# A change to a kernel

A Trainium2 kernel in Tile for eight cores. Each change is traced through the code before it is run; then its result is given, and at the end why.

## The inputs

From the reference program:

~~~python
D_MODEL = 1024
BATCH = 1
SEQ = 1024
DEPTH = 1
D_MIX = D_MODEL
ATTN_WIDTH = D_MIX // 2
HEAD_DIM = 64
N_HEADS = ATTN_WIDTH // HEAD_DIM
CONV_WIDTH = D_MIX - ATTN_WIDTH
CONV_GROUPS = CONV_WIDTH // HEAD_DIM
CONV_K = 31
D_IN = 3 * ATTN_WIDTH + N_HEADS + 2 * CONV_WIDTH
D_FF = int(math.ceil((8 * D_MODEL / 3) / 256) * 256)
Q_BLOCK = 128
N_MOD = 6
EPS = 1e-6
kernel_name = "fox_conformer_hymba_adaln_trunk"
_drawn_inputs = setup_float32
def setup_float32(seed: int = 0) -> dict:
    key = jax.random.key(0)
    ks = jax.random.split(key, 24)
    f32 = jnp.float32
    L, D = DEPTH, D_MODEL
    def nrm(k, shape, s):
        return jax.random.normal(k, shape, f32) * s
    x = jax.random.normal(ks[0], (BATCH, SEQ, D), f32)
    c = jax.random.normal(ks[1], (BATCH, D), f32)
    w_in = jnp.concatenate([
        nrm(ks[2], (L, D, 3 * ATTN_WIDTH), D ** -0.5),
        nrm(ks[3], (L, D, N_HEADS), 0.5 * D ** -0.5),
        nrm(ks[4], (L, D, 2 * CONV_WIDTH), D ** -0.5),
    ], axis=-1)
    b_f = 2.5 + 0.5 * jax.random.normal(ks[5], (L, N_HEADS), f32)
    conv_w = nrm(ks[6], (L, CONV_K, CONV_WIDTH), CONV_K ** -0.5)
    conv_b = nrm(ks[7], (L, CONV_WIDTH), 0.01)
    conv_ln_g = 1.0 + nrm(ks[8], (L, CONV_WIDTH), 0.05)
    conv_ln_b = nrm(ks[9], (L, CONV_WIDTH), 0.01)
    w_o = nrm(ks[10], (L, D_MIX, D), D_MIX ** -0.5)
    w_ffn_in = nrm(ks[11], (L, D, 2 * D_FF), D ** -0.5)
    w_ffn_out = nrm(ks[12], (L, D_FF, D), D_FF ** -0.5)
    mix_pre_g = 1.0 + nrm(ks[13], (L, D), 0.05)
    mix_post_g = 1.0 + nrm(ks[14], (L, D), 0.05)
    ffn_pre_g = 1.0 + nrm(ks[15], (L, D), 0.05)
    ffn_post_g = 1.0 + nrm(ks[16], (L, D), 0.05)
    ada_w = nrm(ks[17], (L, D, N_MOD * D), 0.5 * D ** -0.5)
    ada_b = nrm(ks[18], (L, N_MOD * D), 0.01)
    return {"x": x, "c": c, "w_in": w_in, "b_f": b_f, "conv_w": conv_w, "conv_b": conv_b,
            "conv_ln_g": conv_ln_g, "conv_ln_b": conv_ln_b, "w_o": w_o,
            "w_ffn_in": w_ffn_in, "w_ffn_out": w_ffn_out,
            "mix_pre_g": mix_pre_g, "mix_post_g": mix_post_g,
            "ffn_pre_g": ffn_pre_g, "ffn_post_g": ffn_post_g,
            "ada_w": ada_w, "ada_b": ada_b}
def setup_float32(seed=0):
    import zlib
    import numpy as np
    out = dict(_drawn_inputs(seed))
    spreads = {}
    factors = {'conv_b': 8.0,
     'conv_ln_g': 3.939,
     'conv_ln_b': 34.732,
     'mix_pre_g': 3.01,
     'mix_post_g': 3.767,
     'ffn_pre_g': 2.845,
     'ffn_post_g': 4.234,
     'ada_b': 3.682}
    for name, (base, spread) in spreads.items():
        noise = np.random.default_rng([zlib.crc32(name.encode()), seed]).standard_normal(out[name].shape)
        drawn = base * np.exp(spread * noise) if base else spread * noise
        out[name] = __import__('jax').numpy.asarray(drawn.astype(out[name].dtype))
    for name, factor in factors.items():
        out[name] = (out[name] * factor).astype(out[name].dtype)
    return out
def setup_inputs():
    return {k: jnp.asarray(v).astype(jnp.bfloat16) for k, v in setup_float32(0).items()}
~~~

## The kernel

This version passes the check below. Parts that the changes do not touch are left out, as marked.

~~~python
from concourse import mybir
import concourse.bass as bass
from concourse.libnrt import CoreAddress, get_dma_mask_from_physical, logical_to_physical_core_id
BF = mybir.dt.bfloat16
F32 = mybir.dt.float32
I32 = mybir.dt.int32
ALU = mybir.AluOpType
ACTF = mybir.ActivationFunctionType
AX = mybir.AxisListType
EPS = 1e-6
NEG = -1e30
SH8 = ("core_a", "core_b", "hbm")
POOL = mybir.EngineType.Pool
SP = mybir.EngineType.SP
PE = mybir.EngineType.PE
DVE = mybir.EngineType.DVE
ACT = mybir.EngineType.Activation
def input_shard_spec():
    return {
        "c": (None, SH8),
        "ada_w": (None, SH8, None),
        "conv_w": (None, None, SH8),
        "conv_b": (None, SH8),
        "b_f": (None, SH8),
    }
def peer(arm, src, dst):
    base = arm.logical - arm.logical % 8
    me = logical_to_physical_core_id(base + src, arm.node_id_4)
    to = logical_to_physical_core_id(base + dst, arm.node_id_4)
    a = CoreAddress.from_physical(to)
    return a.pnc, a.rid, get_dma_mask_from_physical(me, to)
class Region:
    def __init__(self, ap):
# ... lines 34 to 51 left out
        self.fp32 = "32" in str(ap.dtype)
    def meets(self, o):
        if self.psum:
            return True
        if not (self.p0 < o.p1 and o.p0 < self.p1 and self.f0 < o.f1 and o.f0 < self.f1):
            return False
        step = self.step or o.step
        if step and all(x.step in (0, step) and x.f0 % step + x.run <= step for x in (self, o)):
            if all(x.step or x.f1 - x.f0 == x.run for x in (self, o)):
                a, b = self.f0 % step, o.f0 % step
                return a < b + o.run and b < a + self.run
        return True
class Unit:
    def __init__(self, eng, i):
        self.eng, self.i = eng, i
        self.fns, self.reads, self.writes = [], [], []
        self.dur = 0.0
        self.lat = 0.0
        self.deps = {}
        self.users = []
        self.dma = 0.0
# ... lines 73 to 77 left out
class Engine:
    def __init__(self, plan, key, obj):
        self._plan, self._key, self._obj = plan, key, obj
    def __getattr__(self, method):
        def call(*args, **kw):
            return self._plan.op(self._key, self._obj, method, args, kw)
        return call
class Plan:
    def __init__(self, nc):
        self.nc = nc
        self.units, self.open = [], None
        self.pe = Engine(self, "pe", nc.tensor)
        self.act = Engine(self, "act", nc.scalar)
        self.dve = Engine(self, "dve", nc.vector)
        self.pool = Engine(self, "pool", nc.gpsimd)
        self.access = {}
        self.slots, self.tags = {}, {}
        self.boost = 0.0
    def unit(self, eng=None):
        plan = self
        class Ctx:
            def __enter__(self):
                plan.open = Unit(eng, len(plan.units))
                return plan.open
            def __exit__(self, *exc):
                u, plan.open = plan.open, None
                plan.add(u)
        return Ctx()
    def op(self, key, obj, method, args, kw):
        is_ap = lambda a: hasattr(a, "ap") and hasattr(a, "tensor")
        outs_, ins_ = [], []
# ... lines 109 to 115 left out
        assert u.eng in (None, key)
        u.eng = key
# ... lines 118 to 126 left out
        return u
    def cost(self, key, method, w, r, kw, args):
        n = w[0].n
        if method in ("tensor_reduce", "reduce_max", "bn_stats"):
# ... lines 131 to 148 left out
        return 0.065 + n * per + (0.065 if small else 0)
    def load(self, fn, writes, dur, after=(), issue=0.42):
        u = Unit("sp", len(self.units))
        u.fns.append(fn)
        u.writes = [Region(a) for a in writes]
        u.dur, u.dma, u.lat = issue, dur, 0.0
        self.add(u)
        for a in after:
            u.deps[a] = True
        return u
    def send(self, fn, reads, writes, dur, hold=0.1):
        u = Unit("pool", len(self.units))
        u.fns.append(fn)
        u.reads = [Region(a) for a in reads]
        u.writes = [Region(a) for a in writes]
        u.dur, u.dma, u.lat = hold, dur, 0.0
        self.add(u)
        return u
    def add(self, u):
# ... lines 168 to 170 left out
        for r, write in [(x, False) for x in u.reads] + [(x, True) for x in u.writes]:
            for (o, ou, owrite) in self.access.get(r.name, []):
# ... lines 173 to 175 left out
                if clash and r.meets(o):
                    raw = owrite and not write or ou.eng in ("sp",) or bool(ou.dma)
                    same = ou.eng == u.eng
                    wait = not same or (raw and u.eng != "pe")
                    u.deps[ou] = u.deps.get(ou, False) or wait
        for r, write in [(x, False) for x in u.reads] + [(x, True) for x in u.writes]:
            if r.name not in self.access:
# ... lines 183 to 190 left out
            self.access[r.name].append((r, u, write))
    def named(self, ap, tag, bufs):
        seen = self.tags.setdefault(tag, [])
        name = ap.tensor.name
        if len(seen) >= bufs:
            self.slots[name] = seen[-bufs]
        seen.append(name)
    def after(self, u, first):
        u.deps.setdefault(first, False)
    def run(self, filler, banks=7):
# ... lines 201 to 216 left out
        while ready:
            best = {}
            for u in ready:
                if u.eng == "sp" and u is not sp_next[0]:
                    continue
                if len(u.banks) > len(bank_free):
                    continue
                send = u.eng == "pool" and u.dma
                t = max([free["trigger" if send else u.eng]] + [d.done if full else d.start + d.dur for d, full in u.deps.items()])
                if u.banks:
                    t = max(t, sorted(bank_free)[len(u.banks) - 1])
                best.setdefault(u.eng, []).append((t, u))
            assert best, "no instruction can go next"
            pick = None
            for eng, c in best.items():
                t0 = min(t for t, _ in c)
                t, u = max(((t, u) for t, u in c if t <= t0 + 0.03), key=lambda x: (x[1].prio, -x[1].i))
                if pick is None or t < pick[0]:
                    pick = (t, u)
# ... lines 236 to 238 left out
            end = t + u.dur
            if u.eng == "pool":
                free["trigger"] = max(free["trigger"], t) + (u.dur if u.dma else 0.06)
                free["pool"] = max(free["pool"], free["trigger"] if u.dma else end)
            else:
                free[u.eng] = end
            if u.dma:
                s = t + (u.dur + 0.65 if u.eng == "sp" else 0.45)
                at = s
                s = max([at] + [b for a, b in wire if a <= at])
                wire.append((at, s + u.dma))
                u.done = s + u.dma + (0.95 if u.eng == "sp" else 0.35)
            else:
                u.done = end + u.lat
            if u.eng == "sp":
                sp_next.pop(0)
            for b in u.banks:
                bank_free.remove(min(bank_free))
                held[b] = True
            for n in {x.name for x in u.reads + u.writes}:
                remaining[n].discard(u)
                if not remaining[n] and n in held:
                    del held[n]
                    bank_free.append(max(x.done for (_, x, _) in self.access[n]))
# ... lines 263 to 267 left out
        assert len(out) == len(us), "some instructions were never ready"
        out.sort(key=lambda u: (u.start, u.i))
        self.out = out
        clock = None
        for u in out:
            if u.eng == "pe":
                if clock is not None and u.start - clock > 0.3:
                    for _ in range(int((u.start - clock) * 2.1)):
                        filler()
# ... lines 277 to 279 left out
def kernel(tc, ins, outs):
    nc = tc.nc
    G = [list(range(8))]
    out = outs[0][0]
    x = ins["x"][0]
    w_in = ins["w_in"][0]
    with (
        tc.sbuf_pool(name="main", bufs=1) as mp,
        tc.psum_pool(name="ps", bufs=8) as pp,
        tc.manual_schedule(engines={PE, DVE, ACT, POOL, SP}),
    ):
        P = Plan(nc)
        V, A, GP, TE = P.dve, P.act, P.pool, P.pe
        def bank(name, shape=None, dt=F32):
            return pp.tile(shape or [128, 512], dt, name=name, tag="b")
        def T(name, shape, dt=F32, **kw):
            t = mp.tile(shape, dt, name=name, **kw)
            P.named(t[:], kw.get("tag", name), kw.get("bufs", 1))
            return t
        ident = T("ident", [128, 128], BF)
        maskn = T("maskn", [128, 128], BF)
        maskt = T("maskt", [128, 128], BF)
        tri = T("tri", [128, 128])
        onesf = T("onesf", [128, 128])
        fold = [T(f"fold{b}", [128, 128]) for b in range(2)]
        zb = T("zb", [128, 128], BF)
        wfi = T("wfi", [128, 8, 2, 1408], BF)
# ... lines 307 to 310 left out
        RB = T("RB", [128, 8, 64], BF)
        rbs = T("rbs", [128, 64], BF)
        dg = T("dg", [64, 64], BF)
        ND = (2, 4)
# ... lines 315 to 317 left out
        XT = [T(f"XT{b}", [128, 8, 8, 64], BF) for b in range(2)]
        OT = [T(f"OT{b}", [128, 2, 8, 256], BF) for b in range(2)]
# ... lines 320 to 325 left out
        FC = [T(f"FC{b}", [64, 8, 64], BF) for b in range(2)]
        FA = [T(f"FA{b}", [64, 8, 64], BF) for b in range(2)]
        h2 = [T(f"h2{b}", [128, 2, 8, 64], BF) for b in range(2)]
        act = [T(f"act{b}", [128, 2, 11, 64], BF) for b in range(2)]
        actR = [T(f"actR{b}", [128, 11, 64], BF) for b in range(2)]
        xo = T("xo", [128, 1024], BF, tag="xa0")
        xn = T("xn", [128, 1024], BF, tag="xa1")
        xts = T("xts", [128, 2, 8, 64], BF, tag="xa2")
        ada = T("ada", [128, 6144], BF)
        win = T("win", [128, 8, 321], BF)
        ccol = T("ccol", [128, 1], BF)
        vA = T("vA", [56, 128], BF)
        vB = T("vB", [32, 128], BF)
        vTA = T("vTA", [128, 56])
        vTB = T("vTB", [128, 32])
        cw = T("cw", [16, 128], BF)
        cbr = T("cbr", [128, 64], BF)
        bfc = T("bfc", [128, 1], BF)
        qa = T("qa", [68, 1024], BF)
        ka = T("ka", [68, 1024], BF)
        va = T("va", [128, 8, 65], BF)
        dW = T("dW", [128, 16, 64], BF)
        id2 = T("id2", [128, 64], BF)
        w2 = T("w2", [128, 16])
        onesr = T("onesr", [128, 128], BF)
        U = [T(f"U{b}", [128, 544], BF) for b in range(2)]
        lf = T("lf", [128, 8])
        before = T("before", [128, 8, 8])
        sc = [T(f"sc{b}", [64, 8, 64], BF) for b in range(2)]
        sa = [T(f"sa{b}", [64, 8, 64], BF) for b in range(2)]
        dma = nc.sync.dma_start
        nc.scalar.preload_act_table_set("natural_log_exp_and_others")
        nc.scalar.dma_start(out=ccol[:], in_=ins["c"][:, :].rearrange("o p -> p o"))
        nc.scalar.dma_start(out=ada[:, 0:1024], in_=ins["ada_w"][0][:, 0:1024])
        pid = nc.sync.partition_id()
        SYNC = mybir.DependencyInfo(mybir.DependencyClass.Sync, mybir.DependencyReason.DATA)
        def load(out_, in_, behind=None, slow=1.0, **kw):
            n = 1
            for k in out_.shape:
                n *= k
            def issue():
                d = dma(out=out_, in_=in_)
                if behind is not None:
                    tc.add_manual_dep(d.ins, behind.ret.ins.name, SYNC, reason="load order")
                return d
            return P.load(issue, [out_], n * 2 / 330e3 * slow, after=[behind] if behind else [], **kw)
        P.load(lambda: None, [ccol[:]], 0.06, issue=0.0)
        P.load(lambda: None, [ada[:, 0:1024]], 0.79, issue=0.0)
        for b in range(2):
            load(xo[64 * b : 64 * b + 64, :], x[bass.ds(pid * 64 + 512 * b, 64), :], issue=0.6)
        load(ada[:, 1024:2048], ins["ada_w"][0][:, 1024:2048])
        def vload(t, name, r, n):
            load(t[r : r + n, :], ins[name][:, :].rearrange("o (r c) -> (o r) c", c=128))
        vload(vA, "ada_b", 8, 48)
        vload(vA, "mix_pre_g", 0, 8)
        wv = w_in[:, 0:1536].rearrange("(k p) (g c) -> p k g c", p=128, c=512)
        wg = w_in[:, 1544:2568].rearrange("(k p) (g c) -> p k g c", p=128, c=512)
        def load_qkv(g, behind=None):
            load(win[:, :, 64 * g : 64 * g + 64], wv[:, :, g, bass.ds(pid * 64, 64)], behind, slow=1.83)
        load_qkv(0)
        load_qkv(1)
        queue = []
        def bulk(out_, in_):
            queue.append(load(out_, in_, queue[-2]))
        def later_loads(after):
            load_qkv(2, after)
            load(
                win[:, :, 192:193],
                w_in[:, 1536:1544].rearrange("(k p) c -> p k c", p=128)[:, :, bass.ds(pid, 1)],
                slow=70,
            )
            for g in range(2):
                load(win[:, :, 193 + 64 * g : 257 + 64 * g], wg[:, :, g, bass.ds(pid * 64, 64)], slow=1.83)
            load(bfc[:], ins["b_f"][:, :].partition_broadcast(128)[:, 0, :], slow=70)
            load(cw[0:16, 0:64], ins["conv_w"][0][0:31:2, :])
            load(cw[0:15, 64:128], ins["conv_w"][0][1:31:2, :])
            load(cbr[0:1], ins["conv_b"][:, :])
        def bulk_loads():
            for c0 in range(2048, 6144, 2048):
# ... lines 405 to 414 left out
            for h in range(2):
                load(xr[0][64 * h : 64 * h + 64, :], x[bass.ds(pid * 64, 64), 512 * h : 512 * h + 512])
            for q in range(4):
                load(
                    xr[1][32 * q : 32 * q + 32, :].rearrange("p (s j) -> p s j", s=2),
                    x[bass.ds(pid * 64 + 512, 64), 256 * q : 256 * q + 256].rearrange("(s t) j -> t s j", s=2),
                )
            par = pid % 2
            wfv = ins["w_ffn_in"][0].rearrange("(k p) (g h c) -> p k g h c", p=128, g=2, h=2)
            for f0, n in groups:
                for g in range(2):
                    for kq in range(2):
                        bulk(
                            wfi[:, 4 * kq : 4 * kq + 4, g, f0 * 128 : (f0 + n) * 128],
                            wfv[:, 4 * kq : 4 * kq + 4, g, bass.ds(par, 1), f0 * 128 : (f0 + n) * 128],
                        )
        wof = {}
        def bulk_out():
            wov = ins["w_ffn_out"][0].rearrange("(h k p) d -> p h k d", p=128, h=2)
            par = pid % 2
            wfa = T("wfa", [128, 6, 1024], BF, tag="ada")
            wfb = T("wfb", [128, 6, 1024], BF, tag="wo")
            spots = [(wfo, i) for i in range(10)] + [(t, i) for t in (wfa, wfb) for i in range(6)]
            for f, spot in zip([*range(0, 8), *range(11, 19), *range(8, 11), *range(19, 22)], spots):
                wof[f] = spot
            for f in (0, 2, 4, 6, 11, 13, 15, 17, 8, 10, 19, 21):
                m = 2 if f not in (10, 21) else 1
                t, i = wof[f]
                bulk(t[:, i : i + m], wov[:, bass.ds(1 - par if f >= 11 else par, 1), f % 11 : f % 11 + m, :])
        groups = [(0, 4), (4, 4), (8, 3)]
        def sel(o, i, op, fill, pat, cm_, base=0):
            GP.affine_select(
                out=o, in_=i, compare_op=op, fill=fill, base=base, pattern=pat, channel_multiplier=cm_
            )
        half = T("half", [128, 1])
        GP.memset(cw[:], 0.0)
        GP.memset(cbr[:], 0.0)
        V.memset(half[:], -0.5)
        ln2 = T("ln2", [64, 1])
        V.memset(ln2[:], 0.6931471805599453)
        V.memset(zb[:], 0.0)
        onesr_set = V.memset(onesr[:], 1.0)
        V.memset(onesf[:], 1.0)
        def rsqrt(v, name):
            P, n = v.shape
            r = T(name + "_r", [P, n], tag="rsr", bufs=4)
            GP.tensor_tensor(r[:], v[:], half[0:P].to_broadcast([P, n]), ALU.pow)
            return r
        sel(ident[:], zb[:], ALU.not_equal, 1.0, [[-1, 128]], 1)
        ss = T("ss", [128, 2])
        v0 = T("v0", [128, 1])
        ce = T("ce", [128, 1])
        cact = T("cact", [128, 1], BF)
        A.activation(ce[:], ccol[:], ACTF.Exp, scale=-1.0)
        V.tensor_scalar(ce[:], ce[:], 1.0, None, ALU.add)
        V.reciprocal(ce[:], ce[:])
        V.tensor_tensor(cact[:], ce[:], ccol[:], ALU.mult)
        ms_copies = []
        lns = []
        def mod_partial(c0, n, name, late=()):
            p = bank(name + "p", [128, 32])
            for j0 in range(0, n, 8):
                with P.unit() as u:
                    for j in range(j0, j0 + 8):
                        TE.matmul(
                            p[:, j : j + 1],
                            ada[:, (c0 + j) * 128 : (c0 + j + 1) * 128],
                            cact[:],
                            start=True,
                            stop=True,
                        )
                for o in late:
# ... lines 487 to 489 left out
            return s
        shared = [RB, M1, M2, *XT, *FC, *FA, *h2, *actR, *OT]
        with tc.collective(replica_groups=G, shared_outs=[t[:] for t in shared], sems=25) as cc:
            def bc(i, dst, src, wire, **kw):
                def issue():
                    inc = cc.remote_dma_broadcast_einops(dst, src, remote_sem=cc.sems[i], **kw)
                    cc.wait_inc(cc.sems[i], inc, acquire=[dst])
                return P.send(issue, [src], [dst], wire)
            def swap(i, dst, src):
                def issue():
                    for arm in tc.SwitchCoreId([POOL]):
                        pnc, rid, mask = peer(arm, arm.logical % 8, arm.logical % 8 ^ 1)
                        cc.remote_dma(
                            dst, src, remote_sem=cc.sems[i], pid=pnc, routing_id=rid, dma_engine_mask=mask
                        )
                        cc.wait_inc(cc.sems[i], mask.bit_count(), acquire=[dst])
                P.send(issue, [src], [dst], 0.3, hold=0.35)
            AGP = "R p k t -> S p k R t"
            P.boost = 20.0
            squares = lambda r: (
                A.activation(xn[r, 0:512], xo[r, 0:512], ACTF.Square, scale=1.0 / 32, accum_out=ss[r, 0:1]),
                V.scalar_tensor_tensor(
# ... lines 512 to 517 left out
            for g in range(2):
                px = bank("xtr", [128, 4, 64], BF)
                with P.unit():
                    for k in range(4):
                        kk = 4 * g + k
                        TE.transpose(px[:, k, :], xo[0:64, 128 * kk : 128 * kk + 128], ident[0:64, 0:64])
                if g:
                    V.tensor_copy(xts[:, 0, 4:8], px[:])
# ... lines 526 to 530 left out
            vp = bank("vp", [128, 56], BF)
            TE.transpose(vp[:], vA[:], ident[0:56, 0:56])
            rx = T("rx", [128, 1])
            def token_scale(r):
                V.scalar_tensor_tensor(v0[r], ss[r, 0:1], EPS, ss[r, 1:2], ALU.add, ALU.add)
                GP.tensor_tensor(rx[r], v0[r], half[r], ALU.pow)
            token_scale(top)
            V.tensor_scalar(dg[:], ident[0:64, 0:64], rx[top, 0:1], None, ALU.mult)
            prb = bank("prb", [128, 64])
            TE.matmul(prb[:], onesr[0:64, :], dg[:], start=True, stop=True)
            sent = V.tensor_copy(rbs[:], prb[:])
            rb_send = bc(21, RB[:], rbs[:], 0.36, repeat="R p t -> S p R t")
# ... lines 543 to 557 left out
            P.boost = 0.0
            def evac_mod(eng, dst, src, a, s):
                if eng is A:
                    return eng.activation(dst, src, ACTF.Identity, scale=a, bias=s)
                else:
                    return eng.tensor_scalar(dst, src, a, s, ALU.mult, ALU.add)
            warm = bank("warm")
            def filler():
                nc.tensor.matmul(
                    warm[:], zb[:], zb[:].unsqueeze(1).to_broadcast([128, 4, 128]), start=True, stop=True
                )
            pts = [bank("xtp", [128, 4, 64], BF) for _ in range(2)]
            for k in range(8):
                TE.transpose(pts[k // 4][:, k % 4], xn[low, 128 * k : 128 * k + 128], ident[low, low])
            def norm_0(k):
                X = XT[0][:].rearrange("p k r t -> p k (r t)")
                if k % 2 == 0:
                    rb = RB[:].rearrange("p r t -> p (r t)").unsqueeze(1).to_broadcast([128, 2, 512])
                    V.tensor_tensor(X[:, k : k + 2], X[:, k : k + 2], rb, ALU.mult)
                evac_mod(A if k in (1, 3, 5) else V, X[:, k], X[:, k], a1[:, k : k + 1], mod[:, k : k + 1])
# ... lines 578 to 592 left out
            for b in range(2):
                GP.memset(U[b][64:128, 541:544], 0.0)
            sel(tri[:], onesf[:], ALU.is_ge, 0.0, [[1, 128]], -1)
            sel(
                before[:],
# ... lines 598 to 616 left out
            def conv_weights():
                wp = bank("wp", [128, 16], BF)
                P.after(TE.transpose(wp[:], cw[:], ident[0:16, 0:16]), H[0].uv)
                V.tensor_scalar(w2[:], wp[:], 0.5, None, ALU.mult)
                GP.tensor_tensor(
                    dW[:],
                    id2[:].unsqueeze(1).to_broadcast([128, 16, 64]),
                    w2[:].unsqueeze(2).to_broadcast([128, 16, 64]),
                    ALU.mult,
                )
            class Half:
                pass
            H = [Half(), Half()]
            def half_slices(hf):
                return slice(512 * hf, 512 * hf + 512), slice(4 * hf, 4 * hf + 4)
# ... lines 632 to 658 left out
            def proj_qk(hf, ks):
                h = H[hf]
                if ks[0] == 0:
                    h.X = XT[hf][:].rearrange("p k r t -> p k (r t)")
                    h.pqk = bank("pqk")
                with P.unit() as h.uqk:
                    for k in ks:
                        TE.matmul(h.pqk[:], win[:, k, 0:128], h.X[:, k, :], start=k == 0, stop=k == 7)
            def proj_g(hf, ks):
                h = H[hf]
                if ks[0] == 0:
                    h.pg = bank("pg")
                with P.unit():
                    for k in ks:
                        TE.matmul(h.pg[:], win[:, k, 193:321], h.X[:, k, :], start=k == 0, stop=k == 7)
            def qk_out(hf):
                hs, _ = half_slices(hf)
                pqk = H[hf].pqk
                A.activation(qa[0:64, hs], pqk[0:64], ACTF.Copy, scale=0.125)
                V.tensor_copy(ka[0:64, hs], pqk[64:128])
# ... lines 679 to 704 left out
            def aug(hf, cols, dst, name):
                hs, _ = half_slices(hf)
                p = bank(name)
                with P.unit():
                  for t in range(4):
                    TE.matmul(
                        p[64:68, 128 * t : 128 * t + 128], cols[:, t, :], ident[:], start=True, stop=True
                    )
                A.copy(dst[64:68, hs], p[64:68, :])
            def tanh_tables():
                with P.unit("act") as u:
                    u.fns.append(lambda: nc.scalar.preload_act_table_set("exp_and_others"))
                    u.dur = 1.3
                for o in lns:
                    P.after(u, o)
                H[1].tables = u
# ... lines 721 to 733 left out
            def gate3(hf):
                if hf == 0:
                    V.tensor_tensor(U[0][0:64, 30:542], H[0].sg[:], H[0].pg[0:64], ALU.mult)
                else:
                    V.scalar_tensor_tensor(U[1][0:64, 30:542], H[1].sg[:], 1.0, H[1].pg[0:64], ALU.add, ALU.mult)
                if hf == 1:
                    V.tensor_copy(U[1][0:64, 0:30], U[0][0:64, 512:542])
                GP.tensor_copy(U[hf][64:128, 0:541], U[hf][0:64, 1:542])
# ... lines 742 to 762 left out
            def negmax(hf):
                nm = H[hf].nm
                qau = T("qau", [128, 4, 4], BF, bufs=2)
                GP.memset(qau[:, :, 0:2], 1.0)
                nv = nm[:, :, 0]
                if hf == 1:
                    V.tensor_tensor(nv, nm[:, :, 0], nm[:, :, 1], ALU.max)
                V.tensor_scalar(qau[:, :, 2], nv, -1.0, None, ALU.mult)
                V.scalar_tensor_tensor(qau[:, :, 3], nv, -1.0, qau[:, :, 2], ALU.mult, ALU.subtract)
                H[hf].qau = qau
# ... lines 773 to 795 left out
            def conv(hf, ts):
# ... lines 797 to 799 left out
                for t in ts:
                    with P.unit():
                        for p in range(16):
                            TE.matmul(
                                pcv[:, t, :],
                                U[hf][:, 128 * t + 2 * p : 128 * t + 2 * p + 128],
                                dW[:, p, :],
                                start=p == 0,
                                stop=False,
                            )
                        TE.matmul(pcv[:, t, :], onesr[:], cbr[:], start=False, stop=True)
            def conv_send(hf):
                pcv = H[hf].pcv
                sv = sc[hf][:].rearrange("p (b a) c -> p a b c", a=2)
                for a in range(2):
                    A.copy(sv[:, a], pcv[64 * a : 64 * a + 64])
                bc(4 + hf, FC[hf][:], sc[hf][:], 0.18, rearrange="R p S f -> S p R f")
            def pv_mm(hf):
                PT = H[hf].PT
                po = bank("po", [128, 4, 65])
                for t in range(4):
                    i = 4 * hf + t
                    with P.unit():
                        for j in range(i + 1):
                            TE.matmul(
                                po[:, t, :],
                                PT[j][:, 128 * t : 128 * t + 128],
# ... lines 827 to 831 left out
            def pv_send(hf):
                po = H[hf].po
                rc = T("rc", [128, 4], bufs=2)
                V.reciprocal(rc[:], po[:, :, 64])
                sv = sa[hf][:].rearrange("p (b a) c -> p a b c", a=2)
# ... lines 837 to 845 left out
            def mod2_send():
                ms2 = mod_partial(16, 32, "ms2", late=lns)
                bc(3, M2[:], ms2[:], 0.36, repeat="R p f -> S p R f")
            def mod2():
                vpb = bank("vpb", [128, 32], BF)
                TE.transpose(vpb[:], vB[:], ident[0:32, 0:32])
                V.tensor_copy(vTB[:], vpb[:])
                V.tensor_scalar(vTB[:, 24:32], vTB[:, 24:32], 0.5, None, ALU.mult)
            def mod2_recv():
                V.tensor_reduce(mod[:, 16:48], M2[:].rearrange("p r f -> p f r"), AX.X, ALU.add)
                V.tensor_tensor(mod[:, 16:48], mod[:, 16:48], vTA[:, 24:56], ALU.add)
                V.scalar_tensor_tensor(a2[:], mod[:, 32:40], 1.0, vTB[:, 0:8], ALU.add, ALU.mult)
                V.tensor_tensor(gg[:, 0:8], mod[:, 16:24], vTB[:, 8:16], ALU.mult)
                V.tensor_tensor(gg[:, 8:16], mod[:, 40:48], vTB[:, 16:24], ALU.mult)
            def gate_row(gi, rows):
# ... lines 861 to 863 left out
                for b, nd in enumerate(ND):
                    m, n = 128 // nd, 8 // nd
                    pr_ = bank("prow")
                    with P.unit():
                        for d in range(nd):
                            for j in range(n):
                                TE.matmul(
                                    pr_[m * d : m * d + m, 128 * j : 128 * j + 128],
                                    grep[:, 64 * (n * d + j) : 64 * (n * d + j) + m],
                                    ident[:],
                                    start=True,
                                    stop=True,
                                    **({"tile_position": (0, m * d)} if b else {}),
                                )
                    A.copy(rows[b][:], pr_[:, 0 : 128 * n])
            B = [Half(), Half()]
            def ln(b):
                F = FC[b][:].rearrange("p r c -> p (r c)")
                st = T("st", [64, 6])
                mv = T("mv", [64, 2])
                V.bn_stats(st[:], F)
                V.bn_aggr(mv[:], st[:])
                lv = T("lv", [64, 1])
                V.tensor_scalar(lv[:], mv[:, 1:2], EPS, None, ALU.add)
                lr = rsqrt(lv, "ln")
                cn = T("cn", [64, 512], BF)
                V.tensor_scalar(cn[:], F, mv[:, 0:1], lr[:, 0:1], ALU.subtract, ALU.mult)
                B[b].cn = cn
            def silu_t(b):
                pf = bank("pfc", [128, 4, 64], BF)
                for j in range(4):
                    TE.transpose(pf[:, j, :], B[b].cn[:, 128 * j : 128 * j + 128], ident[0:64, 0:64])
                B[b].pf = pf
            def silu(b):
                th = T("th", [128, 4, 64])
                zh = T("zh", [128, 4, 64])
                wide = [128, 4, 64]
                V.tensor_tensor(
                    zh[:], B[b].pf[:], vTB[:, 24:28].unsqueeze(2).to_broadcast(wide), ALU.mult
                )
                V.tensor_tensor(zh[:], zh[:], vTB[:, 28:32].unsqueeze(2).to_broadcast(wide), ALU.add)
                P.after(A.activation(th[:], zh[:], ACTF.Tanh), H[1].tables)
                Ft = T("Ft", [128, 8, 64], BF, bufs=2)
                V.scalar_tensor_tensor(Ft[:, 4:8], th[:], 1.0, zh[:], ALU.add, ALU.mult)
                B[b].Ft = Ft
            def attn_t(b):
                F = FA[b][:].rearrange("p r c -> p (r c)")
                pf = bank("pfa", [128, 4, 64], BF)
                for j in range(4):
                    TE.transpose(pf[:, j, :], F[:, 128 * j : 128 * j + 128], ident[0:64, 0:64])
                B[b].pfa = pf
            def attn_f(b):
                V.tensor_copy(B[b].Ft[:, 0:4], B[b].pfa[:])
            def parts(b):
                return [slice(0, 512)] if b == 0 else [slice(0, 256), slice(256, 512)]
            def tiles(b, ps_, lhs, rhs, p, start, stop):
                nd = ND[b]
                m, n = 128 // nd, 1024 // nd
                for d in range(nd):
                    TE.matmul(
                        ps_[m * d : m * d + m],
                        lhs[:, m * p : m * p + m],
                        rhs[:, n * d : n * d + n],
                        start=start,
                        stop=stop,
                        skip_group_check=True,
                        **({"tile_position": (0, m * d)} if b else {}),
                    )
            def o_proj(b):
                py = bank("py")
                conv_, attn_ = (4, 5, 6, 7), (0, 1, 2, 3)
                for p, c in enumerate(parts(b)):
                    for rs in (conv_, attn_):
                        with P.unit() as u:
                            for r in rs:
                                tiles(b, py[:, c], B[b].Ft[:, r, :], wo[:, r, :], p, r == 4, r == 3)
                            u.dur /= ND[b]
                B[b].py = py
            def square(y, out_):
                junk = T("junk", [128, 512], BF)
                n = y.shape[-1]
                return A.activation(junk[:, 0:n], y, ACTF.Square, accum_out=out_)
            def total(b, s_, n, name):
                ps_ = bank(name, [128, n])
                TE.matmul(ps_[:], fold[b][:], s_, start=True, stop=True)
                return ps_
            def rstd(ps_, n, name):
                v = T(name + "v", [128, n], tag="rms_v", bufs=2)
                V.tensor_scalar(v[:], ps_[:], EPS, None, ALU.add)
                return rsqrt(v, name)
            def xx(b):
                np_ = len(parts(b))
                B[b].S = T("S", [128, 3, np_], tag=f"S{b}")
                for p, c in enumerate(parts(b)):
                    square(xr[b][:, c], B[b].S[:, 2, p : p + 1])
                V.tensor_scalar(B[b].S[:, 2], B[b].S[:, 2], 1024 / ND[b] * EPS, None, ALU.add)
            def res(b):
                py, S = B[b].py, B[b].S
                np_ = len(parts(b))
                q1 = T("q1", [128, np_], tag="rms_s", bufs=2)
                for p, c in enumerate(parts(b)):
                    square(py[:, c], q1[:, p : p + 1])
                s1_ = total(b, q1[:], np_, "rmsp")
                w = T("wy", [128, 512], tag="wy")
                wide = [128, np_, 512 // np_]
                V.tensor_tensor(
                    w[:].rearrange("p (s j) -> p s j", s=np_),
                    py[:].rearrange("p (s j) -> p s j", s=np_),
                    g1r[b][:].unsqueeze(1).to_broadcast(wide),
                    ALU.mult,
                )
                for p, c in enumerate(parts(b)):
                    square(w[:, c], S[:, 1, p : p + 1])
                r1 = rstd(s1_, np_, "y")
                junk2 = T("junk2", [128, 512], BF)
                for p, c in enumerate(parts(b)):
                    V.scalar_tensor_tensor(
                        junk2[:, c], w[:, c], 2.0, xr[b][:, c], ALU.mult, ALU.mult, accum_out=S[:, 0, p : p + 1]
                    )
                ps_ = total(b, S[:].rearrange("p a s -> p (a s)"), 3 * np_, "rmsp2")
                t = T("x1t", [128, np_], tag="rms_t", bufs=2)
                v = T("x1v", [128, np_], tag="rms_v", bufs=2)
                if np_ == 1:
                    V.tensor_scalar(t[:], ps_[:, 1:2], r1[:, 0:1], ps_[:, 0:1], ALU.mult, ALU.add)
                    V.tensor_scalar(v[:], t[:], r1[:, 0:1], ps_[:, 2:3], ALU.mult, ALU.add)
                else:
                    V.tensor_tensor(t[:], ps_[:, 2:4], r1[:], ALU.mult)
                    V.tensor_tensor(t[:], t[:], ps_[:, 0:2], ALU.add)
                    V.tensor_tensor(t[:], t[:], r1[:], ALU.mult)
                    V.tensor_tensor(v[:], t[:], ps_[:, 4:6], ALU.add)
                V.tensor_scalar(v[:], v[:], EPS, None, ALU.max)
                r2 = rsqrt(v, "x1")
                x1[b] = T(f"x1{b}", [128, 512], tag=f"xa{b}")
                hn = T("hn", [128, 1024], BF, tag="xa2")
                for p, c in enumerate(parts(b)):
                    V.scalar_tensor_tensor(x1[b][:, c], w[:, c], r1[:, p : p + 1], xr[b][:, c], ALU.mult, ALU.add)
# ... lines 1000 to 1002 left out
            def res3(b):
                ph = [bank("ph", [128, 2, 128], BF) for _ in range(2)]
                for j in range(4):
                    dst = ph[j // 2][:, j % 2, :] if b == 0 else ph[j % 2][:, j // 2, :]
                    TE.transpose(dst, B[b].hn[:, 128 * j : 128 * j + 128], ident[:])
                for i in range(4):
                    for e in range(2):
# ... lines 1010 to 1020 left out
            def ffn_half(b, gi, g):
# ... lines 1022 to 1025 left out
                for f in range(n):
                    with P.unit() as u:
                        for k in range(8):
                            c0 = (f0 + f) * 128
                            TE.matmul(
                                pb[:, 0 : 128 * n].rearrange("p (s f t) -> p f s t", s=2, t=64)[:, f],
                                wfi[:, k, g, c0 : c0 + 128],
# ... lines 1033 to 1040 left out
            def ffn_act(b, gi):
                f0, n = groups[gi]
                pgu = B[b].pgu
                w = 128 * n
                tg = T("tg", [128, 512], BF, bufs=2)
                A.activation(tg[:, 0:w], pgu[0][:, 0:w], ACTF.Tanh, scale=0.5)
                t1 = T("t1", [128, 512], bufs=2)
                V.scalar_tensor_tensor(t1[:, 0:w], tg[:, 0:w], 1.0, pgu[0][:, 0:w], ALU.add, ALU.mult)
                V.scalar_tensor_tensor(
                    act[b][:, :, f0 : f0 + n, :].rearrange("p s f t -> p s (f t)"),
                    t1[:, 0:w].rearrange("p (s c) -> p s c", s=2),
                    0.5,
                    pgu[1][:, 0:w].rearrange("p (s c) -> p s c", s=2),
                    ALU.mult,
                    ALU.mult,
                )
                swap((10, 11, 17, 18, 19, 20)[3 * b + gi], actR[b][:, f0 : f0 + n], act[b][:, 1, f0 : f0 + n])
            def ffn_in(b, gi):
                ffn_half(b, gi, 0)
                ffn_half(b, gi, 1)
                ffn_act(b, gi)
            def ffn_out(b, p, fs, first=False, last=False):
                if first:
                    n = 512 if b == 0 else 256
                    B[b].po = B[b].po + [bank("pyo", [128, n])] if p else [bank("pyo", [128, n])]
                ps_ = B[b].po[p]
                with P.unit() as u:
                    for f in fs:
                        t_, i = wof[f]
                        tiles(
                            b,
                            ps_[:],
                            act[b][:, 0, f, :] if f < 11 else actR[b][:, f - 11, :],
                            t_[:, i, :],
                            p,
                            first and f == fs[0],
                            last and f == fs[-1],
                        )
                    u.dur /= ND[b]
            def finish(b, p):
                ps_ = B[b].po[p]
                c = parts(b)[p]
                n = c.stop - c.start
                q3 = T("q3", [128, 1], tag="rms_s", bufs=2)
                square(ps_[:], q3[:])
                s3 = total(b, q3[:], 1, "rmsp")
                w = T("w3", [128, n], tag="eg" if b == 1 and p == 0 else "wy")
                V.tensor_tensor(w[:], ps_[:], g2r[b][:], ALU.mult)
                ry = rstd(s3, 1, "o")
                ob = T("ob", [128, n], BF) if b == 0 else T("ob1", [128, n], BF, tag="tg", bufs=2)
                for h in range(n // 256):
                    finish_half(b, p + h, w[:, 256 * h : 256 * h + 256], ry, ob[:, 256 * h : 256 * h + 256])
            def finish_half(b, h, w, ry, ob):
                hc = slice(256 * h, 256 * h + 256)
                V.scalar_tensor_tensor(ob, w, ry[:, 0:1], x1[b][:, hc], ALU.mult, ALU.add)
                sem = cc.sems[12 + 2 * b + h]
                def issue():
                    for arm in tc.SwitchCoreId([POOL]):
                        me = arm.logical % 8
                        pnc, rid, mask = peer(arm, me, 0)
                        cc.remote_dma(
                            OT[b][:, h, me],
                            ob,
                            remote_sem=sem,
                            pid=pnc,
                            routing_id=rid,
                            dma_engine_mask=mask,
                        )
                        if me == 0:
                            total = sum(peer(arm, r, 0)[2].bit_count() for r in range(8))
                            cc.wait_inc(sem, total, acquire=[OT[b][:, h]])
                P.send(issue, [ob], [OT[b][:, h]], 1.5, hold=0.35)
            def store(b):
                for h in range(2):
                    store_half(b, h)
            def store_half(b, h):
                def issue():
                    with tc.If(pid == 0):
                        if b == 0:
                            for d in range(2):
                                c0 = 512 * d + 256 * h
                                dma(
                                    out=out[0:512, c0 : c0 + 256].rearrange("(r t) j -> t r j", t=64),
                                    in_=OT[b][64 * d : 64 * d + 64, h],
                                )
                        else:
                            for q in range(4):
                                dma(
                                    out=out[512:1024, 256 * q : 256 * q + 256].rearrange(
                                        "(r s t) j -> s t r j", s=2, t=32
                                    )[h],
                                    in_=OT[b][32 * q : 32 * q + 32, h],
                                )
                u = P.load(issue, [], 1.5, issue=1.2)
                u.reads = [Region(OT[b][:, h])]
                for o in P.units[:-1]:
                    if any(r.name == u.reads[0].name and r.meets(u.reads[0]) for r in o.writes):
                        u.deps[o] = True
            lo, hi, al = range(4), range(4, 8), range(8)
            f4, f8, f11 = range(4), range(8), range(11)
            mod2()
            queue_hold = []
            for hf in range(2):
                base = 8.0 * (1 - hf)
                P.boost = base + 6.0
                for k in (al if hf == 0 else (lo, hi)):
                    proj_qk(hf, [k] if hf == 0 else k)
                qk_out(hf)
                P.boost = base + 10.0
                proj_v(hf)
                v_out(hf)
                if hf == 1:
                    tanh_tables()
                P.boost = base + 6.0
                if hf == 0:
                    conv_weights()
                cum(hf)
                cum2(hf)
                aug(hf, H[hf].kau, ka, "pk")
                P.boost = base
                proj_g(hf, lo)
                proj_g(hf, hi)
                gate1(hf)
                gate3(hf)
                if hf == 0:
                    P.boost = 4.0
                    mod2_send()
                    mod2_recv()
                    gate_row(0, g1r)
                P.boost = base + 6.0
                s1(hf, f4)
# ... lines 1172 to 1197 left out
            for b in range(2):
                P.boost = 3.0 * (1 - b)
                own, far, end = range(0, 8), range(11, 19), [*range(8, 11), *range(19, 22)]
                if b == 0:
                    ffn_out(b, 0, own, first=True)
                    ffn_out(b, 0, far)
                    ffn_out(b, 0, end, last=True)
                    finish(b, 0)
                    store(b)
                else:
                    for p in range(2):
                        P.boost = 4.0 * (1 - p)
                        ffn_out(b, p, own, first=True)
                        ffn_out(b, p, far)
                        ffn_out(b, p, end, last=True)
                        finish(b, p)
                        store_half(b, p)
            P.run(filler)
~~~

## The check

Each version is built for the chip and then run in the instruction-level simulator with its race detector on. The run must end, and the outputs must be finite and agree with the reference within bounds. A version can fail by a data race, a semaphore race, a deadlock, NaN or inf, wrong values, a read of memory that it has not written, or a refusal by the build. The simulator fills memory that was never written with NaN and refuses most reads of bytes that still belong to an earlier tile. Tile gives a tile its slot at its first write; tiles of one tag take their slots in the order in which the code first writes them, while other ready work may be reordered; a deadlock over slots is found when the kernel is built.

## Change 1, to the kernel above

~~~diff
--- before.py
+++ after.py
@@ -358,6 +358,7 @@
         nc.scalar.dma_start(out=ccol[:], in_=ins["c"][:, :].rearrange("o p -> p o"))
         nc.scalar.dma_start(out=ada[:, 0:1024], in_=ins["ada_w"][0][:, 0:1024])
         pid = nc.sync.partition_id()
+        pid_act = nc.scalar.partition_id()
         SYNC = mybir.DependencyInfo(mybir.DependencyClass.Sync, mybir.DependencyReason.DATA)
         def load(out_, in_, behind=None, slow=1.0, **kw):
             n = 1
@@ -450,6 +451,8 @@
         GP.memset(cw[:], 0.0)
         GP.memset(cbr[:], 0.0)
         V.memset(half[:], -0.5)
+        epsc = T("epsc", [128, 2])
+        V.memset(epsc[:], EPS / 128)
         ln2 = T("ln2", [64, 1])
         V.memset(ln2[:], 0.6931471805599453)
         V.memset(zb[:], 0.0)
@@ -943,14 +946,14 @@
                 junk = T("junk", [128, 512], BF)
                 n = y.shape[-1]
                 return A.activation(junk[:, 0:n], y, ACTF.Square, accum_out=out_)
-            def total(b, s_, n, name):
+            def total(b, s_, n, name, eps=False):
                 ps_ = bank(name, [128, n])
-                TE.matmul(ps_[:], fold[b][:], s_, start=True, stop=True)
+                if eps:
+                    TE.matmul(ps_[:], onesf[:], epsc[:, 0:n], start=True, stop=False)
+                TE.matmul(ps_[:], fold[b][:], s_, start=not eps, stop=True)
                 return ps_
             def rstd(ps_, n, name):
-                v = T(name + "v", [128, n], tag="rms_v", bufs=2)
-                V.tensor_scalar(v[:], ps_[:], EPS, None, ALU.add)
-                return rsqrt(v, name)
+                return rsqrt(ps_, name)
             def xx(b):
                 np_ = len(parts(b))
                 B[b].S = T("S", [128, 3, np_], tag=f"S{b}")
@@ -963,7 +966,7 @@
                 q1 = T("q1", [128, np_], tag="rms_s", bufs=2)
                 for p, c in enumerate(parts(b)):
                     square(py[:, c], q1[:, p : p + 1])
-                s1_ = total(b, q1[:], np_, "rmsp")
+                s1_ = total(b, q1[:], np_, "rmsp", eps=True)
                 w = T("wy", [128, 512], tag="wy")
                 wide = [128, np_, 512 // np_]
                 V.tensor_tensor(
@@ -1083,7 +1086,7 @@
                 n = c.stop - c.start
                 q3 = T("q3", [128, 1], tag="rms_s", bufs=2)
                 square(ps_[:], q3[:])
-                s3 = total(b, q3[:], 1, "rmsp")
+                s3 = total(b, q3[:], 1, "rmsp", eps=True)
                 w = T("w3", [128, n], tag="eg" if b == 1 and p == 0 else "wy")
                 V.tensor_tensor(w[:], ps_[:], g2r[b][:], ALU.mult)
                 ry = rstd(s3, 1, "o")
@@ -1114,28 +1117,35 @@
                 for h in range(2):
                     store_half(b, h)
             def store_half(b, h):
-                def issue():
-                    with tc.If(pid == 0):
+                def issue(eng, who, parts_):
+                    with tc.If(who == 0):
                         if b == 0:
                             for d in range(2):
                                 c0 = 512 * d + 256 * h
-                                dma(
+                                eng(
                                     out=out[0:512, c0 : c0 + 256].rearrange("(r t) j -> t r j", t=64),
                                     in_=OT[b][64 * d : 64 * d + 64, h],
                                 )
                         else:
-                            for q in range(4):
-                                dma(
+                            for q in parts_:
+                                eng(
                                     out=out[512:1024, 256 * q : 256 * q + 256].rearrange(
                                         "(r s t) j -> s t r j", s=2, t=32
                                     )[h],
                                     in_=OT[b][32 * q : 32 * q + 32, h],
                                 )
-                u = P.load(issue, [], 1.5, issue=1.2)
-                u.reads = [Region(OT[b][:, h])]
-                for o in P.units[:-1]:
-                    if any(r.name == u.reads[0].name and r.meets(u.reads[0]) for r in o.writes):
-                        u.deps[o] = True
+                split = b == 1 and h == 1
+                for key in ("sp", "act") if split else ("sp",):
+                    if key == "sp":
+                        fn = lambda: issue(dma, pid, range(2) if split else range(4))
+                    else:
+                        fn = lambda: issue(nc.scalar.dma_start, pid_act, range(2, 4))
+                    u = P.load(fn, [], 0.75 if split else 1.5, issue=0.8 if split else 1.5 if b else 0.8)
+                    u.eng = key
+                    u.reads = [Region(OT[b][:, h])]
+                    for o in P.units[:-1]:
+                        if any(r.name == u.reads[0].name and r.meets(u.reads[0]) for r in o.writes):
+                            u.deps[o] = True
             lo, hi, al = range(4), range(4, 8), range(8)
             f4, f8, f11 = range(4), range(8), range(11)
             mod2()
~~~

### Trace

1. The hunks in order.
   - After `pid`: `pid_act = nc.scalar.partition_id()`, a partition id read on the scalar engine.
   - Before `ln2`: a new tile `epsc`, [128, 2] float32, own tag, filled by `V.memset(epsc[:], EPS / 128)`.
   - `total` gains `eps=False`. With it set, a matmul of `onesf` by `epsc[:, 0:n]` opens the group in `ps_`, and the `fold` matmul continues it.
   - `rstd` loses its tile `v` (tag `rms_v`) and the vector add of EPS. It now returns `rsqrt(ps_, name)`.
   - `res`: `s1_` is formed with `eps=True`.
   - `finish`: `s3` is formed with `eps=True`.
   - `store_half`: `issue` takes an engine, an id and a range. For b = 1, h = 1 the four stores are split between sync and scalar.

2. `pid_act` and its use. It is created at the top, outside any `If`, on the scalar engine. `fn` for key "act" is `issue(nc.scalar.dma_start, pid_act, range(2, 4))`, so `tc.If(who == 0)` tests a value made on the engine that issues the DMAs. Could the lambdas bind wrongly, since they run late in `P.run`? Each reads `issue`, `dma`, `pid`, `pid_act` and `split`; `split` is local to one `store_half` call and does not change in the loop. `u.fns` already holds the lambda when `fn` is rebound. The binding is right.

3. `epsc`. Who writes it before its first read? `V.memset(epsc[:], EPS / 128)` covers all 128 partitions and both columns, and the readers use `epsc[:, 0:n]` with n = 1 or 2: `np_` is 1 for b = 0 and 2 for b = 1, and `finish` passes 1. The memset is recorded by the plan on the vector engine and the matmul on the tensor engine, so `add` makes a cross-engine dependency (`wait = not same or ...`). Growth is 8 bytes before padding. Read after write is covered.

4. The accumulation in `total`. The first matmul is `onesf[:]` (128 by 128 ones, `V.memset(onesf[:], 1.0)`) with `epsc`, `start=True, stop=False`. Each output is 128 * (1e-6 / 128) = 1e-6 = EPS. The second is `fold` with `start=not eps` = False, `stop=True`, and adds. Is another group able to clear the bits between the two? The tile is its own bank under tag "b", and filler matmuls write `warm`, another live tile. The order on the tensor engine follows the dependency on `ps_`. So `ps_` holds sum + EPS, the same value that `tensor_scalar(v, ps_, EPS, add)` made. Both operands are float32, as `fold` and `q1` were. For the third `total` call in `res`, "rmsp2", `eps` stays False, and the group is the old single matmul. The numbers agree.

5. `rstd`. The line is now `return rsqrt(ps_, name)`. `rsqrt` was not changed:
   `r = T(name + "_r", [P, n], tag="rsr", bufs=4)` and
   `GP.tensor_tensor(r[:], v[:], half[0:P].to_broadcast([P, n]), ALU.pow)`.
   What is `v` now? `ps_` comes from `total`, where `ps_ = bank(name, [128, n])`, and `bank` is `pp.tile(...)` from `tc.psum_pool(name="ps", bufs=8)`. So `v` is a PSUM tile. Which engine is `GP`? `V, A, GP, TE = P.dve, P.act, P.pool, P.pe`, and `self.pool = Engine(self, "pool", nc.gpsimd)`. `GP.tensor_tensor` is therefore a GpSimd instruction whose first input is PSUM.

6. Did any earlier call give `rsqrt` PSUM? In `ln`, `lv` is an SBUF tile written by `V.tensor_scalar`. In the old `rstd`, `v` was `T(...)`, an SBUF tile; the vector add was what carried the sum out of PSUM. In `res`, the second call `rsqrt(v, "x1")` takes the SBUF tile `x1v`. `token_scale` uses `v0`, also SBUF. So the removed line also did the evacuation, and the new PSUM operand is first of its kind.

7. Could the instruction be moved to another engine? `Engine.__getattr__` calls `self._plan.op(self._key, self._obj, method, args, kw)`. The printed part of `op` sets `u.eng = key` and asserts `u.eng in (None, key)`. Some lines of `op` are left out, but `_obj` is `nc.gpsimd`, an explicit engine rather than an engine-agnostic call, so no printed line chooses a different one. The Trainium skill's page on PSUM states that GpSimd cannot touch PSUM at all, with zero PSUM read ports, and that a GpSimd operation with a PSUM operand fails the back end's verifier ("GPSIMD Instructions cannot access PSUM"). The operand is not legal on that engine.

8. Where is it reached? `res(0)` computes `r1 = rstd(s1_, np_, "y")`, with `s1_` a [128, 1] PSUM tile; `res(1)` does so with [128, 2]; `finish` does so with `ry = rstd(s3, 1, "o")`. `finish` is called unconditionally in the printed last loop, for b = 0 and twice for b = 1. Every build therefore emits the instruction at least three times, whatever the schedule.

9. The split store, briefly. `P.load` builds a unit with eng "sp" and empty writes, then `u.eng = key` is set before `P.run`, so the readiness list sees "act". Writes are empty and reads are assigned afterwards, so `add` misses no dependency it used to find; the loop over `P.units[:-1]` adds the writers of `OT[b][:, h]` by hand. For the second unit the loop also visits the sync unit, which has no writes. Output ranges: q 0 to 1 on sync, q 2 to 3 on scalar, four disjoint column blocks of 256. No bytes are written twice, and both only read `OT[1]`.

10. `u.done` for the act unit in `run` uses the non-"sp" branch, `0.45` and `0.35`. These are model times. Nothing printed depends on them for correctness.

11. The weighing. The EPS fold, the new constant and the split store close. What remains is the GpSimd `pow` reading `s1_` or `s3` straight from PSUM, certain on every schedule and met while the instruction is built or verified, before any value is computed. The forecast is a refusal by the build over an operand that the engine cannot reach.

Verdict before the run: the build refuses it (chance of passing: 3 in 100).

### Result

The version was refused by the build.

~~~text
ValueError: I-938 (InstTensorTensor): ins[0], tensor 'rmsp_295', is in PSUM, which the Pool engine (nc.gpsimd) cannot read or write, and the compiler refuses it. Issue this instruction on nc.vector or nc.scalar, or give it a tensor in SBUF
~~~

## Why change 1 failed

Another version passed the same check. Against the failing version (the hunks that bear on the fault; 2 others are left out):

~~~diff
--- before.py
+++ after.py
@@ -451,8 +451,6 @@
         GP.memset(cw[:], 0.0)
         GP.memset(cbr[:], 0.0)
         V.memset(half[:], -0.5)
-        epsc = T("epsc", [128, 2])
-        V.memset(epsc[:], EPS / 128)
         ln2 = T("ln2", [64, 1])
         V.memset(ln2[:], 0.6931471805599453)
         V.memset(zb[:], 0.0)
@@ -946,14 +944,14 @@
                 junk = T("junk", [128, 512], BF)
                 n = y.shape[-1]
                 return A.activation(junk[:, 0:n], y, ACTF.Square, accum_out=out_)
-            def total(b, s_, n, name, eps=False):
+            def total(b, s_, n, name):
                 ps_ = bank(name, [128, n])
-                if eps:
-                    TE.matmul(ps_[:], onesf[:], epsc[:, 0:n], start=True, stop=False)
-                TE.matmul(ps_[:], fold[b][:], s_, start=not eps, stop=True)
+                TE.matmul(ps_[:], fold[b][:], s_, start=True, stop=True)
                 return ps_
             def rstd(ps_, n, name):
-                return rsqrt(ps_, name)
+                v = T(name + "v", [128, n], tag="rms_v", bufs=2)
+                V.tensor_scalar(v[:], ps_[:], EPS, None, ALU.add)
+                return rsqrt(v, name)
             def xx(b):
                 np_ = len(parts(b))
                 B[b].S = T("S", [128, 3, np_], tag=f"S{b}")
@@ -966,7 +964,7 @@
                 q1 = T("q1", [128, np_], tag="rms_s", bufs=2)
                 for p, c in enumerate(parts(b)):
                     square(py[:, c], q1[:, p : p + 1])
-                s1_ = total(b, q1[:], np_, "rmsp", eps=True)
+                s1_ = total(b, q1[:], np_, "rmsp")
                 w = T("wy", [128, 512], tag="wy")
                 wide = [128, np_, 512 // np_]
                 V.tensor_tensor(
@@ -1086,7 +1084,7 @@
                 n = c.stop - c.start
                 q3 = T("q3", [128, 1], tag="rms_s", bufs=2)
                 square(ps_[:], q3[:])
-                s3 = total(b, q3[:], 1, "rmsp", eps=True)
+                s3 = total(b, q3[:], 1, "rmsp")
                 w = T("w3", [128, n], tag="eg" if b == 1 and p == 0 else "wy")
                 V.tensor_tensor(w[:], ps_[:], g2r[b][:], ALU.mult)
                 ry = rstd(s3, 1, "o")
~~~

`rstd` in the failing version is only `return rsqrt(ps_, name)`. Its argument comes from `total`, where `ps_ = bank(name, [128, n])`, and `bank` takes tiles from `tc.psum_pool(name="ps", bufs=8)`. `rsqrt` was left as it was: `GP.tensor_tensor(r[:], v[:], half[0:P].to_broadcast([P, n]), ALU.pow)`, with `GP` bound to `P.pool` and so to `nc.gpsimd`. The first input of a Pool instruction is now a PSUM tile. The message names exactly this: `ins[0]`, tensor `rmsp_295`, and "rmsp" is the name that both `s1_` and `s3` give to `total`. Which of the two it is the message does not say.

The removed `V.tensor_scalar(v[:], ps_[:], EPS, None, ALU.add)` had done two jobs: it added EPS and it carried the sum from PSUM into the SBUF tile `v`. Moving EPS into the matmul replaced only the first job.

The rule comes from the message, and the Trainium skill's PSUM page says the same of GpSimd. The repair restores `v` and the vector add in `rstd`, which cures the fault; dropping `eps=True` at the two calls and `epsc` keeps EPS from being added twice.

On a chip. The build refuses this version, so no program exists and nothing reaches a chip.

The trace in hindsight. The forecast was right. Steps 5 to 7 decided it: the type of `ps_`, the unchanged `rsqrt`, and the fixed engine behind `GP`.

One false detail is in step 4, "the third `total` call in `res`". The printed `res` calls `total` twice, "rmsp" and then "rmsp2", so it is the second; the third call site is in `finish`. The finding does not depend on it. Step 2 is also loose where it says that each lambda reads `issue`, `dma`, `pid`, `pid_act` and `split`: the sync one reads `issue`, `dma`, `pid` and `split`, and the scalar one reads `issue`, `nc` and `pid_act`. Its conclusion that the binding is right still holds.

Recounted: `finish` runs once for b = 0 and twice for b = 1, so three such instructions at least; 128 * (1e-6 / 128) is 1e-6.

Step 6's "first of its kind" covers printed calls only, and step 7 leaned on partly printed `op`; the message confirms the Pool engine. The split store of steps 2 and 9 was never run in this version, and the hunks shown do not say whether the passing version keeps it.

To carry over. When an add or copy between a matmul result and a GpSimd instruction is folded away, check whether it was also what moved the value from PSUM to SBUF, and follow the tile's pool into each helper that now receives it.
